# Gated delta-rule layer, sliding-window attention with sinks, two convolutional FFNs

A Trainium2 kernel in Tile, and a series of changes to it. Each change is traced through the code, then its result is given.

The kernel runs a gated delta-rule layer over 512 tokens in four chunks of 128, then an FFN, sliding-window attention and a second FFN. `ORDER` interleaves the delta-rule jobs of four head groups through priorities: projections, key products, a triangular solve passed through the DRAM tiles `nd` and `td`, and a chunk-by-chunk state scan. Large projections split fp32 operands into a high and a low part and accumulate three matmuls per K tile in PSUM, while ScalarE and VectorE drain the banks. SBUF rows and pairs share a few tags with fixed slot counts, and later stages reuse the tags of earlier ones through `ROLES` and `YROLE`. No semaphore is written by hand: dependencies between tile accesses, DRAM tiles included, order the engines and the DMAs.

## The inputs

The reference program's inputs, by name, type and shape:

~~~text
x: float32 [1, 512, 1024]
a_norm_w: float32 [1, 1024]
a_w_in: float32 [1, 1024, 6176]
a_conv_w: float32 [1, 4, 4096]
a_a_log: float32 [1, 16]
a_dt_bias: float32 [1, 16]
a_out_norm_w: float32 [1, 128]
a_w_out: float32 [1, 2048, 1024]
kv_norm_w: float32 [1024]
w_kv: float32 [1024, 512]
b_norm_w: float32 [1, 1024]
b_w_q: float32 [1, 1024, 1024]
b_sinks: float32 [1, 16]
b_w_o: float32 [1, 1024, 1024]
rel_bias_table: float32 [32, 16]
ffn_norm_w: float32 [2, 1024]
ffn_w_up: float32 [2, 1024, 5632]
ffn_conv_w: float32 [2, 3, 5632]
ffn_conv_b: float32 [2, 5632]
ffn_w_down: float32 [2, 2816, 1024]
final_norm_w: float32 [1024]
~~~

## The kernel

This version passes the check below.

~~~python
from contextlib import ExitStack
import concourse.bass as bass
import concourse.tile as tile
from concourse import mybir
from concourse.masks import make_identity
from concourse._compat import with_exitstack
F32 = mybir.dt.float32
F32R = mybir.dt.float32r
BF16 = mybir.dt.bfloat16
AF = mybir.ActivationFunctionType
ALU = mybir.AluOpType
AX = mybir.AxisListType
PSUM = bass.MemoryType.PSUM
DRAM = bass.MemoryType.DRAM
P = 128
T = 512
NC = T // P
D = 1024
KD = D // P
EPS = 1e-6
NEG = -1e30
HQK = 8
HV = 16
DFF = 2816
NF = DFF // P
ORDER = [
    "K1 B P0 P1 I0 I1 V0 I2 I3 T1 Q0 Q1 A1 A0 V1 R T0 V2 V3 L0 L1 C0 C1 C2 C3",
    "K0 K1 B n P0 P1 I0 I1 I2 I3 Q0 Q1 R z z z z V2 A1 T0 T1 A0 V0 V1 z V3 L0 L1 g g g C0 C1 C2 C3",
    "K0 K1 B P0 P1 I0 n I1 I2 g I3 Q0 Q1 z R z z A0 A1 T0 V0 V1 V2 V3 T1 L0 g g g g L1 C0 C1 C2 C3 z",
    "K0 K1 B n P0 P1 I0 I1 I2 z I3 Q0 Q1 R A1 z z A0 T0 V0 V1 V2 T1 V3 L0 L1 g g g g C0 C1 C2 C3 N",
    "z g z z z g g g",
]
SHIFT = {"R": 6, "B": -28, "g": -40, "K": -1, "N": 7, "C": -2, "P": -3}
@with_exitstack
def kernel_body(
    ctx: ExitStack,
    tc: tile.TileContext,
    x,
    a_norm_w,
    a_w_in,
    a_conv_w,
    a_a_log,
    a_dt_bias,
    a_out_norm_w,
    a_w_out,
    kv_norm_w,
    w_kv,
    b_norm_w,
    b_w_q,
    b_sinks,
    b_w_o,
    rel_bias_table,
    ffn_norm_w,
    ffn_w_up,
    ffn_conv_w,
    ffn_conv_b,
    ffn_w_down,
    final_norm_w,
    onehot,
    out,
):
    nc = tc.nc
    V, S, G, PE, SP = nc.vector, nc.scalar, nc.gpsimd, nc.tensor, nc.sync
    cp = ctx.enter_context(tc.tile_pool(name="const", bufs=1))
    dp = ctx.enter_context(tc.tile_pool(name="scratch", bufs=1, space=DRAM))
    cnt = [0]
    def nm(s):
        cnt[0] += 1
        return f"{s}_{cnt[0]}"
    wpool = ctx.enter_context(tc.tile_pool(name="weights", bufs=1, side="right"))
    psum = ctx.enter_context(tc.tile_pool(name="ps", bufs=1, space=PSUM))
    BANKS = {"d": 3, "g": 2, "s": 2, "p": 1}
    main = ctx.enter_context(tc.tile_pool(name="main", bufs=1))
    PAIRS = {"sy": 4, "nt": 2, "kT": 2, "qT": 2, "at": 2, "ktok": 2, "vt": 2, "pz": 2, "m32": 1}
    ROWS = {
        "xh": 8,
        "xl": 8,
        "acc": 2,
        "sz": 2,
        "va": 2,
        "dt": 4,
        "ol": 1,
        "zl": 1,
        "rq": 2,
        "S": 2,
        "us": 1,
        "o": 2,
        "p6s": 1,
        "gr": 1,
    }
    def row(tag, dt=F32, n=T):
        return main.tile([P, n], dt, tag=tag, bufs=ROWS[tag], name=nm(tag))
    def pair(tag, dt=F32):
        return main.tile([P, 2, T], dt, tag=tag, bufs=PAIRS[tag], name=nm(tag))
    def bank(tag):
        return psum.tile([P, T], F32, tag=tag, bufs=BANKS[tag], name=nm(tag))
    def const(shape, dt=F32, s="c"):
        return cp.tile(list(shape), dt, name=nm(s))
    def load_stage(w, r0, kt, c0):
        st = wpool.tile([P, 8, 256], F32, tag="stage", bufs=2, name=nm("stage"))
        SP.dma_start(
            st[:, :kt, :],
            w[r0 : r0 + kt * P, c0 : c0 + 256].rearrange("(k p) c -> p k c", p=P),
        )
        return st
    def cast(st, kt, half, m=P):
        hi = wpool.tile([P, 8, P], F32R, tag="whi", bufs=3, name=nm("whi"))
        lo = wpool.tile([P, 8, P], F32R, tag="wlo", bufs=3, name=nm("wlo"))
        src = st[:, :kt, half * P : half * P + m]
        S.copy(hi[:, :kt, :m], src)
        V.tensor_tensor(lo[:, :kt, :m], src, hi[:, :kt, :m].bitcast(F32), op=ALU.subtract)
        return hi, lo
    def mm3(ps, w, kt, xh, xl, first=True, last=True, m=P):
        hi, lo = w
        for k in range(kt):
            PE.matmul(ps, hi[:, k, :m], xh[k], start=first and k == 0, stop=False)
            PE.matmul(ps, hi[:, k, :m], xl[k][:], start=False, stop=False)
            PE.matmul(ps, lo[:, k, :m], xh[k], start=False, stop=last and k == kt - 1)
    def split(src, hi, lo):
        S.copy(hi[:], src)
        V.tensor_tensor(lo[:], src, hi[:].bitcast(F32), op=ALU.subtract)
    def split_scaled(src, col, hi, lo):
        S.activation(hi[:], src, AF.Identity, scale=col)
        V.scalar_tensor_tensor(lo[:], src, col, hi[:].bitcast(F32), op0=ALU.mult, op1=ALU.subtract)
    xs = []
    for c in range(NC):
        xt = main.tile([P, D], F32, tag="sy", bufs=4, name=nm("xt"))
        SP.dma_start(xt[:], x[0, c * P : (c + 1) * P, :])
        xs.append(xt)
    win = a_w_in[0]
    first = wpool.tile([P, 8, 256], F32, tag="stage", bufs=2, name=nm("stage"))
    for i in range(2):
        cs = slice(HQK * P + i * P, HQK * P + (i + 1) * P)
        SP.dma_start(first[:, :, i * P : (i + 1) * P], win[:, cs].rearrange("(k p) c -> p k c", p=P))
    held_stage = {HQK * P: first}
    ident = const([P, P], s="ident")
    make_identity(nc, ident[:])
    identr = const([P, P], F32R, s="identr")
    S.copy(identr[:], ident[:])
    ones = const([P, P], s="ones")
    V.memset(ones[:], 1.0)
    epsc = const([P, 1], s="eps")
    V.memset(epsc[:], EPS)
    onec = ones[:, 0:1]
    warm = const([P, 1], s="warm")
    S.activation(warm[:], epsc[:], AF.Sqrt)
    def columns(parts, n, s, q=SP):
        st = row("acc", n=P)
        r = 0
        for ap in parts:
            k = ap.shape[0]
            q.dma_start(st[r : r + k, :], ap)
            r += k
        ps = bank("g")
        PE.transpose(ps[:, :n], st[:n, :], ident[:n, :n])
        t = const([P, n], s=s)
        V.tensor_copy(t[:], ps[:, :n])
        return t
    norm_c = columns(
        [
            a_norm_w.rearrange("a (r c) -> (a r) c", c=P),
            ffn_norm_w.rearrange("a (r c) -> (a r) c", c=P),
            kv_norm_w.rearrange("(r c) -> r c", c=P),
            b_norm_w.rearrange("a (r c) -> (a r) c", c=P),
            ffn_conv_b.rearrange("a (r c) -> (a r) c", c=P),
        ],
        128,
        "normc",
        q=S,
    )
    NA, NFFN, NKV, NB, CB = 0, 8, 24, 32, 40
    for c in range(NC):
        junk = main.tile([P, D], F32, tag="nt", bufs=2, name=nm("junk"))
        r = const([P, 1], s="rx")
        S.activation(junk[:], xs[c], AF.Square, accum_out=r[:])
        S.activation(r[:], r[:], AF.Sqrt, bias=epsc[:, 0:1], scale=1.0 / D)
        V.reciprocal(r[:], r[:])
        V.tensor_scalar(xs[c][:], xs[c][:], r[:, 0:1], None, op0=ALU.mult)
    xh, xl = [], []
    for k in range(KD):
        ps = bank("g") if k % 2 else bank("s")
        for c in range(NC):
            PE.transpose(ps[:, c * P : (c + 1) * P], xs[c][:, k * P : (k + 1) * P], ident[:])
        h, l = row("xh", F32R), row("xl", F32R)
        split_scaled(ps[:], norm_c[:, NA + k : NA + k + 1], h, l)
        xh.append(h)
        xl.append(l)
    cw_c = columns([a_conv_w[0].rearrange("j (r c) -> (j r) c", c=P)], 128, "cwc")
    def conv_silu(ps, t, o):
        acc = row("acc")
        S.activation(acc[:], ps[:], AF.Identity, scale=cw_c[:, 96 + t : 97 + t])
        for d in range(1, 4):
            col = cw_c[:, 32 * (3 - d) + t : 32 * (3 - d) + t + 1]
            V.scalar_tensor_tensor(acc[:, d:], ps[:, : T - d], col, acc[:, d:], op0=ALU.mult, op1=ALU.add)
        S.activation(o, acc[:], AF.Silu)
        return o
    st = [{} for _ in range(4)]
    def project(c0, i):
        if c0 not in held_stage:
            held_stage[c0] = load_stage(win, 0, 8, c0)
        ps = bank("d")
        mm3(ps[:], cast(held_stage[c0], 8, i), KD, xh, xl)
        return ps
    def key_proj(g, i):
        if i == 0:
            st[g]["k"] = pair("kT")
        conv_silu(project(HQK * P + 256 * g, i), 8 + 2 * g + i, st[g]["k"][:, i, :])
    key_proj(0, 0)
    QKV = 2 * HQK * P + HV * P
    gst = wpool.tile([P, 8, 256], F32, tag="stage", bufs=2, name=nm("gst"))
    G.memset(gst[:, :, 0:48], 0.0)
    c_b = QKV + HV * P
    S.dma_start(gst[:, :, 0:16], win[:, c_b : c_b + 16].rearrange("(k p) c -> p k c", p=P))
    S.dma_start(gst[:, :, 32:48], win[:, c_b + 16 : c_b + 32].rearrange("(k p) c -> p k c", p=P))
    gw = cast(gst, KD, 0, m=48)
    gps = bank("d")
    mm3(gps[:48, :], gw, KD, xh, xl, m=48)
    gp16 = const([48, 2], s="gp16")
    SP.dma_start(gp16[32:48, 0:1], a_a_log.rearrange("a h -> h a"))
    SP.dma_start(gp16[32:48, 1:2], a_dt_bias.rearrange("a h -> h a"))
    nega = const([48, 1], s="nega")
    S.activation(nega[32:48, :], gp16[32:48, 0:1], AF.Exp)
    V.tensor_scalar(nega[32:48, :], nega[32:48, :], -1.0, None, op0=ALU.mult)
    R = row("sz")
    G.memset(R[0:80, :], 0.0)
    dtb = gp16[32:48, 1:2]
    sp_a = row("va")
    S.activation(R[0:16, :], gps[0:16, :], AF.Sigmoid)
    S.activation(sp_a[32:48, :], gps[32:48, :], AF.Abs, bias=dtb)
    S.activation(sp_a[32:48, :], sp_a[32:48, :], AF.Exp, scale=-1.0)
    S.activation(sp_a[32:48, :], sp_a[32:48, :], AF.Ln, bias=ones[32:48, 0:1])
    sp_r = row("va")
    S.activation(sp_r[32:48, :], gps[32:48, :], AF.Relu, bias=dtb)
    V.tensor_tensor(sp_a[32:48, :], sp_a[32:48, :], sp_r[32:48, :], op=ALU.add)
    V.tensor_scalar(sp_r[32:48, :], sp_a[32:48, :], nega[32:48, 0:1], None, op0=ALU.mult)
    for c in range(NC):
        cs = slice(c * P, (c + 1) * P)
        V.tensor_tensor_scan(R[32:48, cs], ones[32:48, 0:P], sp_r[32:48, cs], 0.0, op0=ALU.mult, op1=ALU.add)
    for c in range(NC):
        cs = slice(c * P, (c + 1) * P)
        V.tensor_scalar(
            R[64:80, cs], R[32:48, cs], -1.0, R[32:48, c * P + P - 1 : c * P + P], op0=ALU.mult, op1=ALU.add
        )
    gr = row("gr", F32R)[0:48, :]
    G.memset(gr.bitcast(F32), 0.0)
    S.copy(gr[0:16, :], R[32:48, :])
    ghi2 = row("sz", F32R)
    S.copy(ghi2[32:48, :], R[32:48, :])
    V.tensor_tensor(gr[32:48, :], R[32:48, :], ghi2[32:48, :].bitcast(F32), op=ALU.subtract)
    sk = const([48, 16], s="sk")
    G.memset(sk[:], 0.0)
    G.affine_select(sk[:], sk[:], pattern=[[-1, 16]], compare_op=ALU.not_equal, fill=1.0, base=0, channel_multiplier=1)
    G.affine_select(sk[:], sk[:], pattern=[[-1, 16]], compare_op=ALU.not_equal, fill=1.0, base=-32, channel_multiplier=1)
    skr = const([48, 16], F32R, s="skr")
    S.copy(skr[:], sk[:])
    mneg = row("acc", n=P)
    G.memset(mneg[:], 0.0)
    G.affine_select(
        mneg[:],
        mneg[:],
        pattern=[[1, P]],
        compare_op=ALU.is_ge,
        fill=-(2.0**100),
        base=0,
        channel_multiplier=-1,
    )
    mnegr = const([P, P], F32R, s="mnegr")
    S.copy(mnegr[:], mneg[:])
    gtp = bank("g")
    for c in range(NC):
        PE.transpose(gtp[:, c * 80 : c * 80 + 80], R[0:80, c * P : (c + 1) * P], ident[0:80, 0:80])
    gt = const([P, NC, 80], s="gt")
    S.copy(gt[:], gtp[:, 0 : NC * 80].rearrange("p (c r) -> p c r", c=NC))
    def hc(ap):
        return ap.rearrange("p c h -> p h c")
    beta_t, gc_t, gd_t = hc(gt[:, :, 0:16]), hc(gt[:, :, 32:48]), hc(gt[:, :, 64:80])
    ngc = const([P, 16, NC], s="ngc")
    V.tensor_scalar(ngc[:], gc_t, -1.0, None, op0=ALU.mult)
    egc = const([P, 16, NC], s="egc")
    S.activation(egc[:], gc_t, AF.Exp)
    negegc = const([P, 16, NC], s="negegc")
    V.tensor_scalar(negegc[:], egc[:], -1.0, None, op0=ALU.mult)
    egd = const([P, 16, NC], s="egd")
    S.activation(egd[:], gd_t, AF.Exp)
    gl16 = const([P, 16, NC], s="gl16")
    V.tensor_tensor(gl16[:], gc_t, gd_t, op=ALU.add)
    egl = const([P, 16, NC], s="egl")
    S.activation(egl[:], gl16[:], AF.Exp)
    Xg = main.tile([P, 4, T], F32, tag="Xg", bufs=1, name="Xg")
    G.memset(Xg[:], 0.0)
    pz = [pair("pz")[:, 0, 0:256] for _ in range(2)]
    tmp6 = row("p6s")
    sso = const([P, 16, NC], s="sso")
    f_c = const([P, 16, NC], s="fc")
    sse = const([P, 2, 8, NC], s="sse")
    nk = const([P, 8, NC], s="nk")
    rk2 = const([P, 8, NC], s="rk2")
    brk = const([P, 16, NC], s="brk")
    kap = const([P, 16, NC], s="kap")
    nd = dp.tile([4, 4, NC, 4, 32, 32], F32, name="nd")
    td = dp.tile([4, 4, NC, 4, 32, 32], F32, name="td")
    od = dp.tile([4, P, NC, T], F32, name="od")
    zd = dp.tile([HV, P, T], F32, name="zd")
    yd = dp.tile([HV, P, T], F32, name="yd")
    fconv_rows = ffn_conv_w.rearrange("l j (r c) -> l (j r) c", c=P)
    onw_c = columns(
        [
            fconv_rows[0, 128:132, :],
            fconv_rows[1, 128:132, :],
            a_out_norm_w,
            final_norm_w.rearrange("(r c) -> r c", c=P),
        ],
        17,
        "onwc",
    )
    fcw = [columns([fconv_rows[l, 0:128, :]], 128, "fcw") for l in range(2)]
    def key_norms(g):
        pr = slice(2 * g, 2 * g + 2)
        st[g]["kk"] = pair("m32")
        for i in range(2):
            kT = st[g]["k"][:, i, :]
            ps = bank("g")
            for c in range(NC):
                cs = slice(c * P, (c + 1) * P)
                PE.matmul(ps[:, cs], kT[:, cs], kT[:, cs], start=True, stop=True)
            S.copy(st[g]["kk"][:, i, :], ps[:])
            diag = row("va")
            d3 = diag[:].rearrange("p (c t) -> p c t", c=NC)
            V.tensor_tensor(
                d3,
                ps[:].rearrange("p (c t) -> p c t", c=NC),
                ident[:].unsqueeze(1).to_broadcast([P, NC, P]),
                op=ALU.mult,
            )
            V.tensor_reduce(sse[:, 0, 2 * g + i, :], d3, axis=AX.X, op=ALU.add)
        V.tensor_scalar(sse[:, 0, pr, :], sse[:, 0, pr, :], EPS, None, op0=ALU.add)
        V.reciprocal(rk2[:, pr, :], sse[:, 0, pr, :])
        S.activation(nk[:, pr, :], sse[:, 0, pr, :], AF.Sqrt)
        for i in range(2):
            hs = slice(4 * g + 2 * i, 4 * g + 2 * i + 2)
            V.tensor_tensor(
                brk[:, hs, :],
                beta_t[:, hs, :],
                rk2[:, 2 * g + i : 2 * g + i + 1, :].to_broadcast([P, 2, NC]),
                op=ALU.mult,
            )
            V.tensor_tensor(kap[:, hs, :], brk[:, hs, :], egd[:, hs, :], op=ALU.mult)
    def key_products(g, i):
        st[g]["nt", i] = pair("nt")
        for j in range(2):
            hh = 2 * i + j
            h = 4 * g + hh
            ps = bank("g")
            PE.matmul(ps[:], skr[:, h : h + 1].to_broadcast([48, P]), gr, start=True, stop=False)
            PE.matmul(
                ps[:].rearrange("p (c t) -> p c t", c=NC),
                identr[:],
                mnegr[:].unsqueeze(1).to_broadcast([P, NC, P]),
                start=False,
                stop=True,
            )
            dt = row("dt")
            for c in range(NC):
                cs = slice(c * P, (c + 1) * P)
                S.activation(dt[:, cs], ps[:, cs], AF.Exp, bias=ngc[:, h, c : c + 1])
            d3 = dt[:].rearrange("p (c t) -> p c t", c=NC)
            V.tensor_tensor(d3, d3, brk[:, h, :].unsqueeze(2).to_broadcast([P, NC, P]), op=ALU.mult)
            nt = st[g]["nt", i][:, j, :]
            V.tensor_tensor(nt, st[g]["kk"][:, i, :], dt[:], op=ALU.mult)
            for b in range(4):
                bs = slice(32 * b, 32 * b + 32)
                SP.dma_start(
                    nd[g, hh, :, b, :, :].rearrange("n s c -> s n c"),
                    nt[bs, :].rearrange("p (n c) -> p n c", n=NC)[:, :, bs],
                )
            st[g]["dt", hh] = dt
    def query_proj(g, i):
        if i == 0:
            st[g]["q"] = pair("qT")
        conv_silu(project(256 * g, i), 2 * g + i, st[g]["q"][:, i, :])
    def query_norms(g):
        for i in range(2):
            ps = bank("g")
            junk = row("va")
            for c in range(NC):
                cs = slice(c * P, (c + 1) * P)
                PE.transpose(ps[:, cs], st[g]["q"][:, i, cs], ident[:])
                S.activation(junk[:, cs], ps[:, cs], AF.Square, accum_out=sse[:, 1, 2 * g + i, c : c + 1])
        pr = slice(2 * g, 2 * g + 2)
        V.tensor_scalar(sse[:, 1, pr, :], sse[:, 1, pr, :], EPS, None, op0=ALU.add)
    def query_products(g, i):
        pq = bank("g")
        for c in range(NC):
            cs = slice(c * P, (c + 1) * P)
            PE.matmul(pq[:, cs], st[g]["k"][:, i, cs], st[g]["q"][:, i, cs], start=True, stop=True)
        at = pair("at")
        for j in range(2):
            V.tensor_tensor(at[:, j, :], pq[:], st[g]["dt", 2 * i + j][:], op=ALU.mult)
            st[g]["at", 2 * i + j] = at[:, j, :]
    def key_tokens(g, i):
        ps = bank("g")
        for c in range(NC):
            cs = slice(c * P, (c + 1) * P)
            PE.transpose(ps[:, cs], st[g]["k"][:, i, cs], ident[:])
        kt = pair("ktok")
        for j in range(2):
            V.tensor_tensor(
                kt[:, j, :].rearrange("p (c t) -> p c t", c=NC),
                ps[:].rearrange("p (c t) -> p c t", c=NC),
                kap[:, 4 * g + 2 * i + j, :].unsqueeze(2).to_broadcast([P, NC, P]),
                op=ALU.mult,
            )
            st[g]["kt", 2 * i + j] = kt[:, j, :]
    def value_proj(g, hh):
        i, j = hh // 2, hh % 2
        v = row("va")
        conv_silu(project(2 * HQK * P + 512 * g + 256 * i, j), 16 + 4 * g + hh, v[:])
        if j == 0:
            st[g]["vt", i] = pair("vt")
        ps = bank("g")
        for c in range(NC):
            cs = slice(c * P, (c + 1) * P)
            PE.transpose(ps[:, cs], v[:, cs], ident[:])
        vt = st[g]["vt", i][:, j, :]
        for c in range(NC):
            cs = slice(c * P, (c + 1) * P)
            S.activation(vt[:, cs], ps[:, cs], AF.Copy, scale=nk[:, 2 * g + i, c : c + 1])
        st[g]["v", hh] = vt
    def solve(g, part):
        if part == 0:
            N = main.tile([64, 32, 32], F32, tag="sy", bufs=4, name=nm("sN"))
            Tm = main.tile([64, 32, 32], F32, tag="sy", bufs=4, name=nm("sT"))
            st[g]["N"], st[g]["T"] = N, Tm
            SP.dma_start(N[:], nd[g].rearrange("h n b s c -> (h n b) s c"))
            tf = Tm[:].rearrange("p a b -> p (a b)")
            G.memset(tf, 0.0)
            G.memset(tf[:, 0:1024:33], 1.0)
        N, Tm = st[g]["N"], st[g]["T"]
        for s in range(8 * part, min(8 * part + 8, 31)):
            n, m = 31 - s, s + 1
            tv = tmp6[0:64, : n * m].rearrange("p (a b) -> p a b", a=n)
            V.tensor_tensor(
                tv,
                N[:, s, s + 1 : 32].unsqueeze(2).to_broadcast([64, n, m]),
                Tm[:, s : s + 1, 0:m].to_broadcast([64, n, m]),
                op=ALU.mult,
            )
            V.tensor_tensor(Tm[:, s + 1 : 32, 0:m], Tm[:, s + 1 : 32, 0:m], tv, op=ALU.subtract)
        if part < 3:
            return
        SP.dma_start(td[g].rearrange("h n b s c -> (h n b) s c"), Tm[:])
        for b in range(4):
            bs = slice(32 * b, 32 * b + 32)
            SP.dma_start(
                Xg[bs, :, :].rearrange("p h (n j) -> p (h n) j", n=NC)[:, :, bs],
                td[g, :, :, b, :, :].rearrange("h n c j -> c (h n) j"),
            )
    def levels(g, pr):
        Yt = pair("sy")
        X = Xg[:, 2 * pr : 2 * pr + 2, :]
        V.transpose(Yt[:].rearrange("p h t -> p (h t)"), X.rearrange("p h t -> p (h t)"))
        y4 = Yt[:].rearrange("p h (n j) -> p (h n) j", n=NC)
        x4 = X.rearrange("p h (n j) -> p (h n) j", n=NC)
        n4 = st[g]["nt", pr][:].rearrange("p h (n j) -> p (h n) j", n=NC)
        z = pz[pr]
        p1, p2 = bank("s"), bank("p")
        for c in range(8):
            PE.matmul(p1[32:64, 32 * c : 32 * c + 32], n4[0:32, c, 32:64], x4[0:32, c, 0:32], start=True, stop=True)
        for c in range(8):
            PE.matmul(
                p2[96:128, 32 * c : 32 * c + 32], n4[64:96, c, 96:128], x4[64:96, c, 64:96], start=True, stop=True
            )
        S.copy(z[32:64, :], p1[32:64, 0:256])
        S.copy(z[96:128, :], p2[96:128, 0:256])
        p3, p4 = bank("s"), bank("p")
        for c in range(8):
            PE.matmul(
                p3[32:64, 32 * c : 32 * c + 32], y4[32:64, c, 32:64], z[32:64, 32 * c : 32 * c + 32], start=True, stop=True
            )
        for c in range(8):
            PE.matmul(
                p3[0:32, 32 * c : 32 * c + 32], z[32:64, 32 * c : 32 * c + 32], y4[32:64, c, 32:64], start=True, stop=True
            )
        for c in range(8):
            PE.matmul(
                p4[64:96, 32 * c : 32 * c + 32], z[96:128, 32 * c : 32 * c + 32], y4[96:128, c, 96:128], start=True, stop=True
            )
        blocks = lambda ps, r: ps[r : r + 32, 0:256].rearrange("p (n j) -> p n j", n=8)
        V.tensor_scalar(x4[32:64, :, 0:32], blocks(p3, 32), -1.0, None, op0=ALU.mult)
        V.tensor_scalar(y4[0:32, :, 32:64], blocks(p3, 0), -1.0, None, op0=ALU.mult)
        V.tensor_scalar(y4[64:96, :, 96:128], blocks(p4, 64), -1.0, None, op0=ALU.mult)
        p6 = bank("p")
        for c in range(8):
            PE.matmul(
                p6[64:128, 64 * c : 64 * c + 64], n4[0:64, c, 64:128], x4[0:64, c, 0:64], start=True, stop=True
            )
        p6s = tmp6
        S.copy(p6s[64:128, :], p6[64:128, :])
        p7 = bank("s")
        for c in range(8):
            PE.matmul(
                p7[0:64, 64 * c : 64 * c + 64],
                p6s[64:128, 64 * c : 64 * c + 64],
                y4[64:128, c, 64:128],
                start=True,
                stop=True,
            )
        yb = y4[0:64, :, 64:128]
        V.tensor_tensor(yb, yb, p7[0:64, :].rearrange("p (n j) -> p n j", n=8), op=ALU.subtract)
        st[g]["y", 2 * pr], st[g]["y", 2 * pr + 1] = Yt[:, 0, :], Yt[:, 1, :]
        G.memset(x4[32:64, :, 0:32], 0.0)
    def scan(g, c):
        w = st[g]
        S0 = w.get("S")
        cs = slice(c * P, (c + 1) * P)
        hj = [(h, slice(h * P, (h + 1) * P)) for h in range(4)]
        if c > 0:
            kS, qS = bank("s"), bank("s")
            for x, t in ((kS, w["k"]), (qS, w["q"])):
                for i in range(2):
                    si = slice(256 * i, 256 * i + 256)
                    PE.matmul(x[:, si], t[:, i, cs], S0[:, si], start=True, stop=True)
            rr, qe = row("rq"), row("rq")
            for h, js in hj:
                V.scalar_tensor_tensor(
                    rr[:, js],
                    kS[:, js],
                    negegc[:, 4 * g + h, c : c + 1],
                    w["v", h][:, cs],
                    op0=ALU.mult,
                    op1=ALU.add,
                )
            for h, js in hj:
                S.activation(qe[:, js], qS[:, js], AF.Copy, scale=egc[:, 4 * g + h, c : c + 1])
        pu = bank("s")
        for h, js in hj:
            PE.matmul(
                pu[:, js], w["y", h][:, cs], rr[:, js] if c > 0 else w["v", h][:, cs], start=True, stop=True
            )
        us = row("us")
        S.copy(us[:], pu[:])
        if c < NC - 1:
            pS = bank("p")
            for h, js in hj:
                PE.matmul(pS[:, js], w["kt", h][:, cs], us[:, js], start=True, stop=True)
            sn = row("S")
            if c == 0:
                V.tensor_copy(sn[:], pS[:])
            else:
                for h, js in hj:
                    V.scalar_tensor_tensor(
                        sn[:, js],
                        S0[:, js],
                        egl[:, 4 * g + h, c : c + 1],
                        pS[:, js],
                        op0=ALU.mult,
                        op1=ALU.add,
                    )
            w["S"] = sn
        po = bank("s")
        for h, js in hj:
            PE.matmul(po[:, js], w["at", h][:, cs], us[:, js], start=True, stop=True)
        ot = row("o")
        if c > 0:
            V.tensor_tensor(ot[:], qe[:], po[:], op=ALU.add)
        else:
            V.tensor_copy(ot[:], po[:])
        junk = qe if c > 0 else row("rq")
        for h, js in hj:
            S.activation(junk[:, js], ot[:, js], AF.Square, accum_out=sso[:, 4 * g + h, c : c + 1])
        SP.dma_start(od[g, :, c, :], ot[:])
    def out_norms(g):
        hs = slice(4 * g, 4 * g + 4)
        fs = f_c[:, hs, :].rearrange("p (i j) c -> p i j c", i=2)
        V.tensor_scalar(f_c[:, hs, :], sso[:, hs, :], 1.0 / P, None, op0=ALU.mult)
        for j in range(2):
            V.scalar_tensor_tensor(
                fs[:, :, j, :],
                sse[:, 1, 2 * g : 2 * g + 2, :],
                P * EPS,
                fs[:, :, j, :],
                op0=ALU.mult,
                op1=ALU.add,
            )
        S.activation(f_c[:, hs, :], f_c[:, hs, :], AF.Sqrt)
        V.reciprocal(f_c[:, hs, :], f_c[:, hs, :])
    def gate_proj(h):
        ps = project(QKV + 256 * (h // 2), h % 2)
        sz = row("sz")
        S.activation(sz[:], ps[:], AF.Silu)
        SP.dma_start(zd[h], sz[:])
    def gate(h):
        ot, y = (row("ol"), row("zl")) if h < 12 else (row("dt"), row("va"))
        o3 = ot[:].rearrange("p (c e) -> p c e", c=NC)
        j = h % 4
        SP.dma_start(o3, od[h // 4, :, :, j * P : (j + 1) * P])
        SP.dma_start(y[:], zd[h])
        for c in range(NC):
            cs = slice(c * P, (c + 1) * P)
            S.activation(ot[:, cs], ot[:, cs], AF.Copy, scale=f_c[:, h, c : c + 1])
        pt = bank("g")
        for c in range(NC):
            PE.transpose(pt[:, c * P : (c + 1) * P], ot[:, c * P : (c + 1) * P], ident[:])
        V.scalar_tensor_tensor(y[:], pt[:], onw_c[:, 8:9], y[:], op0=ALU.mult, op1=ALU.mult)
        SP.dma_start(yd[h], y[:])
    rb = dp.tile([16, 384], F32, name="rb")
    sink = const([P, 16], s="sink")
    nsink = const([P, 16], s="nsink")
    def bias_rows():
        SP.dma_start(sink[:], b_sinks[0:1, :].to_broadcast([P, 16]))
        V.tensor_scalar(nsink[:], sink[:], -1.0, None, op0=ALU.mult)
        oh_t = row("gr")
        SP.dma_start(oh_t[0:32, 0:P], onehot)
        SP.dma_start(oh_t[0:32, P : P + 16], rel_bias_table)
        rp = bank("g")
        PE.matmul(rp[0:16, 0:P], oh_t[0:32, P : P + 16], oh_t[0:32, 0:P], start=True, stop=True)
        rv = row("zl")
        V.memset(rv[0:16, 0:384], NEG)
        V.tensor_copy(rv[0:16, P - 1 : 2 * P - 1], rp[0:16, 0:P])
        SP.dma_start(rb[:], rv[0:16, 0:384])
    JOBS = {
        "K": key_proj,
        "P": key_products,
        "I": solve,
        "Q": query_proj,
        "A": query_products,
        "T": key_tokens,
        "V": value_proj,
        "L": levels,
        "C": scan,
        "B": key_norms,
        "R": query_norms,
        "N": out_norms,
    }
    heads = {"z": 0, "g": 0}
    base = tc.cur_priority
    pos = 0
    for i, line in enumerate(ORDER):
        for word in line.split():
            a, n = word[0], [int(d) for d in word[1:]]
            pos += 1
            target = base + 1000 * (100 + pos + SHIFT.get(a, 0))
            with tc.high_priority(tc.cur_priority - target):
                if a in heads:
                    (gate_proj if a == "z" else gate)(heads[a])
                    heads[a] += 1
                elif a.isupper():
                    JOBS[a](i, *n)
                else:
                    JOBS[a.upper()](i - 1, *n)
    ctx.enter_context(tc.high_priority(tc.cur_priority - base - 1000000))
    ROLES = {
        "xh": ["xh"],
        "xl": ["xl"],
        "hsq": ["acc"],
        "sum": ["ol"],
        "pT": ["acc", "acc", "ol"],
        "u": ["sz", "sz", "zl"],
        "ga": ["dt"],
        "va": ["va"],
        "rstd": ["p6s"],
        "qh": ["rq"],
        "ql": ["S"],
    }
    YROLE = ["kT", "qT", "nt", "nt", "sy", "sy", "kT", "qT", "sy", "sy", "at", "at", "ktok", "ktok", "vt", "vt"]
    turn = {}
    def nxt(role, tags):
        turn[role] = turn.get(role, -1) + 1
        return tags[turn[role] % len(tags)]
    def r2(role, dt=F32):
        return row(nxt(role, ROLES[role]), dt)
    def wide(role):
        return pair(nxt("wide", YROLE), F32R)
    yh, yl = [], []
    for h2 in range(HV // 2):
        a, b = wide("G"), wide("L")
        for j in range(2):
            yr = r2("u")
            SP.dma_start(yr[:], yd[2 * h2 + j])
            split(yr[:], a[:, j, :], b[:, j, :])
            yh.append(a[:, j, :])
            yl.append(b[:, j, :])
    h4 = main.tile([P, 4, T], F32, tag="Xg", bufs=1, name="h4")
    h22 = [pair("pz") for _ in range(2)]
    hT = [h4[:, m, :] for m in range(4)] + [h22[m // 2][:, m % 2, :] for m in range(4)]
    for m in range(KD):
        xr = r2("hsq")
        x3 = xr[:].rearrange("p (c e) -> p c e", c=NC)
        SP.dma_start(x3, x[0, :, m * P : (m + 1) * P].rearrange("(c p) e -> p c e", p=P))
        pt = bank("g")
        for c in range(NC):
            PE.transpose(pt[:, c * P : (c + 1) * P], x3[:, c, :], ident[:])
        S.copy(hT[m], pt[:])
    for m2 in range(KD // 2):
        sts = [load_stage(a_w_out[0], 1024 * u, 8, 256 * m2) for u in range(2)]
        for j in range(2):
            m = 2 * m2 + j
            ps = bank("d")
            for u in range(2):
                w = cast(sts[u], 8, j)
                mm3(ps[:], w, 8, yh[8 * u : 8 * u + 8], yl[8 * u : 8 * u + 8], first=u == 0, last=u == 1)
            V.tensor_tensor(hT[m], hT[m], ps[:], op=ALU.add)
    def rstd_cols(h):
        acc = None
        for k in range(KD):
            sq = r2("sum" if acc is None else "hsq")
            S.activation(sq[:], h[k], AF.Square)
            if acc is None:
                acc = sq
            else:
                V.tensor_tensor(acc[:], acc[:], sq[:], op=ALU.add)
        ps = bank("g")
        for c in range(NC):
            PE.matmul(ps[:, c : c + 1], acc[:, c * P : (c + 1) * P], onec, start=True, stop=True)
        rt = const([P, NC], s="rt")
        S.activation(rt[:], ps[:, 0:NC], AF.Sqrt, bias=epsc[:, 0:1], scale=1.0 / D)
        V.reciprocal(rt[:], rt[:])
        return rt
    def rstd_rows(h):
        rt = rstd_cols(h)
        dg = r2("sum")
        V.tensor_tensor(
            dg[:].rearrange("p (c t) -> p c t", c=NC),
            ident[:].unsqueeze(1).to_broadcast([P, NC, P]),
            rt[:].unsqueeze(2).to_broadcast([P, NC, P]),
            op=ALU.mult,
        )
        ps = bank("g")
        PE.matmul(ps[:], ones[:], dg[:], start=True, stop=True)
        r = r2("rstd")
        S.copy(r[:], ps[:])
        return r
    def normed(h, off):
        xh, xl = [], []
        for k in range(KD):
            a, b = r2("xh", F32R), r2("xl", F32R)
            split_scaled(h[k], norm_c[:, off + k : off + k + 1], a, b)
            xh.append(a)
            xl.append(b)
        return xh, xl
    def ffn(l, h, last=False):
        wup, wdn = ffn_w_up[l], ffn_w_down[l]
        uh, ul = normed(h, NFFN + 8 * l)
        rs = rstd_rows(h)
        def tap(j, t):
            i = j * 2 * NF + t
            return fcw[l][:, i : i + 1] if i < 128 else onw_c[:, 4 * l + i - 128 : 4 * l + i - 127]
        def up(w, t, tag):
            ps = bank("d")
            mm3(ps[:], w, KD, uh, ul)
            u = r2("u")
            V.tensor_tensor(u[:], ps[:], rs[:], op=ALU.mult)
            acc = r2(tag)
            b = CB + 2 * NF * l + t
            S.activation(acc[:], u[:], AF.Identity, bias=norm_c[:, b : b + 1], scale=tap(2, t))
            for d in (1, 2):
                V.scalar_tensor_tensor(
                    acc[:, d:], u[:, : T - d], tap(2 - d, t), acc[:, d:], op0=ALU.mult, op1=ALU.add
                )
            return acc
        for t0, t1 in ((0, 12), (12, 22)):
            gh, gl = [], []
            for t in range(t0, t1, 2):
                if l == 0 and t == 6:
                    bias_rows()
                sg = load_stage(wup, 0, 8, t * P)
                sv = load_stage(wup, 0, 8, DFF + t * P)
                gp, lp = wide("G"), wide("L")
                for j in range(2):
                    a = up(cast(sg, 8, j), t + j, "ga")
                    S.activation(a[:], a[:], AF.Silu)
                    b = up(cast(sv, 8, j), NF + t + j, "va")
                    V.tensor_tensor(b[:], a[:], b[:], op=ALU.mult)
                    split(b[:], gp[:, j, :], lp[:, j, :])
                    gh.append(gp[:, j, :])
                    gl.append(lp[:, j, :])
            ku = (t1 - t0) // 2
            for m2 in range(KD // 2):
                sts = [load_stage(wdn, (t0 + u * ku) * P, ku, 256 * m2) for u in range(2)]
                for j in range(2):
                    m = 2 * m2 + j
                    ws = [cast(sts[u], ku, j) for u in range(2)]
                    if last and t1 == NF and m == KD - 1:
                        final(h, lambda ps, ts, u: down(ps, ws, ku, gh, gl, ts, u))
                        continue
                    ps = bank("d")
                    for u in range(2):
                        down(ps[:], ws, ku, gh, gl, slice(0, T), u)
                    V.tensor_tensor(h[m], h[m], ps[:], op=ALU.add)
    def down(ps, ws, ku, gh, gl, ts, u):
        us = slice(u * ku, u * ku + ku)
        a, b = [t[:, ts] for t in gh[us]], [t[:, ts] for t in gl[us]]
        mm3(ps, ws[u], ku, a, b, first=u == 0, last=u == 1)
    def final(h, last_down):
        hw, acc = [], None
        for k in range(KD):
            t = r2("xh")
            hw.append(t)
            if k == KD - 1:
                break
            V.tensor_scalar(t[:], h[k], onw_c[:, 9 + k : 10 + k], None, op0=ALU.mult)
            sq = r2("sum" if acc is None else "hsq")
            S.activation(sq[:], h[k], AF.Square)
            if acc is None:
                acc = sq
            else:
                V.tensor_tensor(acc[:], acc[:], sq[:], op=ALU.add)
        def turned(hf, c, tag):
            pt = bank(tag)
            for k in range(4):
                PE.transpose(pt[:, k * P : (k + 1) * P], hw[4 * hf + k][:, c * P : (c + 1) * P], ident[:])
            return pt
        halves = [bank("d") for _ in range(2)]
        S.activation(warm[:], acc[:, 0:1], AF.Sqrt)
        front = [turned(0, c, t) for c, t in enumerate(["s", "s", "p", "g"])]
        h7, w7 = h[KD - 1], hw[KD - 1]
        sq7 = r2("hsq")
        rt = const([P, NC], s="rt")
        ts = [slice(0, 256), slice(256, 512)]
        def finish(u):
            cs = slice(2 * u, 2 * u + 2)
            S.activation(sq7[:, ts[u]], h7[:, ts[u]], AF.Square)
            V.tensor_scalar(w7[:, ts[u]], h7[:, ts[u]], onw_c[:, 16:17], None, op0=ALU.mult)
            V.tensor_tensor(acc[:, ts[u]], acc[:, ts[u]], sq7[:, ts[u]], op=ALU.add)
            back = [turned(1, 2 * u, "d"), turned(1, 2 * u + 1, "s" if u else "d")]
            ps = bank("g")
            for c in (2 * u, 2 * u + 1):
                PE.matmul(ps[:, c : c + 1], acc[:, c * P : (c + 1) * P], onec, start=True, stop=True)
            S.activation(rt[:, cs], ps[:, cs], AF.Sqrt, bias=epsc[:, 0:1], scale=1.0 / D)
            V.reciprocal(rt[:, cs], rt[:, cs])
            for c in (2 * u, 2 * u + 1):
                for hf, pt in enumerate((front[c], back[c % 2])):
                    y = r2("xl")
                    if hf:
                        S.activation(y[:], pt[:], AF.Copy, scale=rt[:, c : c + 1])
                    else:
                        V.tensor_scalar(y[:], pt[:], rt[:, c : c + 1], None, op0=ALU.mult)
                    SP.dma_start(out[0, c * P : (c + 1) * P, hf * T : (hf + 1) * T], y[:])
        def add(u):
            V.tensor_tensor(h7[:, ts[u]], h7[:, ts[u]], halves[u][:, 0:256], op=ALU.add)
        last_down(halves[0][:, 0:256], ts[0], 0)
        last_down(halves[0][:, 0:256], ts[0], 1)
        add(0)
        last_down(halves[1][:, 0:256], ts[1], 0)
        finish(0)
        last_down(halves[1][:, 0:256], ts[1], 1)
        add(1)
        finish(1)
    Vp = main.tile([P, NC, 256], F32, tag="m32", bufs=1, name="Vp")
    def attention(h):
        toep = rb[:]
        kbh = [wide("G") for g in range(4)]
        kbl = [wide("L") for g in range(4)]
        for a, b in zip(kbh, kbl):
            for t in (a, b):
                G.memset(t[0:64, 1, :].bitcast(F32), 0.0)
                G.memset(t[64:128, 0, :].bitcast(F32), 0.0)
        kxh, kxl = normed(h, NKV)
        rs = rstd_rows(h)
        for kv in range(2):
            st = load_stage(w_kv, 0, 8, 256 * kv)
            for i in range(2):
                ps = bank("d")
                mm3(ps[:], cast(st, 8, i), KD, kxh, kxl)
                f = r2("va")
                V.tensor_tensor(f[:], ps[:], rs[:], op=ALU.mult)
                if kv == 0:
                    for j in range(2):
                        g = 2 * i + j
                        src = f[64 * j : 64 * j + 64, :]
                        near, far = (slice(0, 64), slice(64, 128)) if j == 0 else (slice(64, 128), slice(0, 64))
                        hn_, hf_ = kbh[g][near, j, :], kbh[g][far, 1 - j, :]
                        S.copy(hn_, src)
                        S.copy(hf_, src)
                        V.tensor_tensor(kbl[g][near, j, :], src, hn_.bitcast(F32), op=ALU.subtract)
                        V.tensor_tensor(kbl[g][far, 1 - j, :], src, hn_.bitcast(F32), op=ALU.subtract)
                else:
                    pt = bank("g")
                    for c in range(NC):
                        PE.transpose(pt[:, c * P : (c + 1) * P], f[:, c * P : (c + 1) * P], ident[:])
                    S.copy(Vp[:, :, i * P : (i + 1) * P], pt[:].rearrange("p (c e) -> p c e", c=NC))
        qxh, qxl = normed(h, NB)
        stq = {}
        def query(p):
            if p % 2 == 0:
                stq[p // 2] = load_stage(b_w_q[0], 0, 8, 128 * p)
            bt = r2("u")
            b3 = bt[:].rearrange("p (j k) -> p j k", j=2)
            shifted = bass.AP(toep.tensor, toep.offset + 2 * p * 384, [[1, P], [384, 2], [1, 256]])
            SP.dma_start(b3, shifted)
            ps = bank("d")
            mm3(ps[:], cast(stq[p // 2], 8, p % 2), KD, qxh, qxl)
            qf = r2("va")
            V.scalar_tensor_tensor(qf[:], ps[:], 0.125, rs[:], op0=ALU.mult, op1=ALU.mult)
            qh, ql = r2("qh", F32R), r2("ql", F32R)
            split(qf[:], qh, ql)
            return qh, ql, b3
        def attend(p, qh, ql, b3):
            g = p // 2
            po = bank("p")
            for n in range(NC):
                ns = slice(n * P, (n + 1) * P)
                k0 = max(n - 1, 0) * P
                W = (n + 1) * P - k0
                sc = bank("s")
                s3 = sc[:, 0 : 2 * W].rearrange("p (j k) -> p j k", j=2)
                PE.matmul(s3, qh[:, ns], kbh[g][:, :, k0 : k0 + W], start=True, stop=False)
                PE.matmul(s3, qh[:, ns], kbl[g][:, :, k0 : k0 + W], start=False, stop=False)
                PE.matmul(s3, ql[:, ns], kbh[g][:, :, k0 : k0 + W], start=False, stop=True)
                e = r2("ga")
                e3 = e[:, 0 : 2 * W].rearrange("p (j k) -> p j k", j=2)
                V.tensor_tensor(e3, s3, b3[:, :, W - 1 :: -1], op=ALU.add)
                sm = cp.tile([P, 8], F32, tag="sm", bufs=6, name=nm("sm"))
                mx, ngm, den, es = sm[:, 0:2], sm[:, 2:4], sm[:, 4:6], sm[:, 6:8]
                V.tensor_reduce(mx, e3, axis=AX.X, op=ALU.max)
                V.scalar_tensor_tensor(ngm, mx, -1.0, nsink[:, 2 * p : 2 * p + 2], op0=ALU.mult, op1=ALU.min)
                V.tensor_tensor(es, sink[:, 2 * p : 2 * p + 2], ngm, op=ALU.add)
                S.activation(es, es, AF.Exp)
                for j in range(2):
                    S.activation(e3[:, j, :], e3[:, j, :], AF.Exp, bias=ngm[:, j : j + 1], accum_out=den[:, j : j + 1])
                V.tensor_tensor(den, den, es, op=ALU.add)
                V.reciprocal(den, den)
                for j in range(2):
                    if j == 1:
                        S.activation(e3[:, j, :], e3[:, j, :], AF.Copy, scale=den[:, j : j + 1])
                    else:
                        V.tensor_scalar(e3[:, j, :], e3[:, j, :], den[:, j : j + 1], None, op0=ALU.mult)
                pt = bank("g")
                nt = 2 * W // P
                for b in range(nt):
                    bs = slice(b * P, (b + 1) * P)
                    PE.transpose(pt[:, bs], e[:, bs], ident[:])
                pT = r2("pT")
                S.copy(pT[:, 0 : 2 * W], pt[:, 0 : 2 * W])
                for b in range(nt):
                    j, kb = b // (nt // 2), b % (nt // 2)
                    PE.matmul(
                        po[64 * j : 64 * j + 64, ns],
                        Vp[:, k0 // P + kb, 64 * g : 64 * g + 64],
                        pT[:, b * P : (b + 1) * P],
                        start=kb == 0,
                        stop=kb == nt // 2 - 1,
                    )
            if p % 2 == 0:
                at[:] = [wide("G"), wide("L")]
            a, b = at[0][:, p % 2, :], at[1][:, p % 2, :]
            split(po[:], a, b)
            return a, b
        ah, al, at = [], [], []
        qs = [query(0), query(1)]
        for p in range(8):
            a, b = attend(p, *qs[p])
            ah.append(a)
            al.append(b)
            if p + 2 < 8:
                qs.append(query(p + 2))
        for m2 in range(KD // 2):
            st = load_stage(b_w_o[0], 0, 8, 256 * m2)
            for j in range(2):
                m = 2 * m2 + j
                ps = bank("d")
                mm3(ps[:], cast(st, 8, j), KD, ah, al)
                V.tensor_tensor(h[m], h[m], ps[:], op=ALU.add)
    ffn(0, hT)
    attention(hT)
    ffn(1, hT, last=True)
_INS = [
    "x",
    "a_norm_w",
    "a_w_in",
    "a_conv_w",
    "a_a_log",
    "a_dt_bias",
    "a_out_norm_w",
    "a_w_out",
    "kv_norm_w",
    "w_kv",
    "b_norm_w",
    "b_w_q",
    "b_sinks",
    "b_w_o",
    "rel_bias_table",
    "ffn_norm_w",
    "ffn_w_up",
    "ffn_conv_w",
    "ffn_conv_b",
    "ffn_w_down",
    "final_norm_w",
]
_OUTS = [((1, T, D), "float32")]
_STARTS = list(range(16)) + [16, 19, 21, 24, 27, 31, 35, 40, 46, 52, 59, 67, 77, 87, 99, 113, 128]
def kernel(**inputs):
    import numpy as _np
    import concourse.bacc as _bacc
    import concourse.tile as _tile
    from concourse import mybir as _mybir
    from concourse.bass_utils import run_bass_kernel_spmd as _run
    nc = _bacc.Bacc("TRN2", target_bir_lowering=False, num_devices=1)
    onehot = _np.zeros((32, P), _np.float32)
    for b in range(32):
        for d in range(_STARTS[b], _STARTS[b + 1]):
            onehot[b, d] = 1.0
    arrays, args = {}, []
    for name in _INS + ["onehot"]:
        a = onehot if name == "onehot" else _np.ascontiguousarray(inputs[name])
        arrays[f"in_{name}_dram"] = a
        args.append(nc.dram_tensor(f"in_{name}_dram", a.shape, _mybir.dt.from_np(a.dtype), kind="ExternalInput").ap())
    for i, (shape, dtype) in enumerate(_OUTS):
        dt = _mybir.dt.from_np(_np.dtype(dtype))
        args.append(nc.dram_tensor(f"out_{i}_dram", shape, dt, kind="ExternalOutput").ap())
    with _tile.TileContext(nc) as tc:
        kernel_body(tc, *args)
    r = _run(nc, [arrays], core_ids=[0])
    return r.results[0]["out_0_dram"]
~~~

## The check

Each version is built for the chip and then run in the instruction-level simulator with its race detector on. The run must end, and the outputs must be finite and agree with the reference within bounds. A version can fail by a data race (a PSUM bank conflict among them), a semaphore race, a deadlock, NaN or inf, wrong values, a read of memory that it has not written, or a refusal by the build. The simulator fills memory that was never written with NaN and refuses most reads of bytes that still belong to an earlier tile. Tile gives a tile its slot at its first write; tiles of one tag take their slots in the order in which the code first writes them, while other ready work may be reordered; a deadlock over slots is found when the kernel is built.

## Change 1, to the kernel above

~~~diff
--- before.py
+++ after.py
@@ -241,17 +241,17 @@
         V.tensor_scalar(
             R[64:80, cs], R[32:48, cs], -1.0, R[32:48, c * P + P - 1 : c * P + P], op0=ALU.mult, op1=ALU.add
         )
-    gr = row("gr", F32R)[0:48, :]
+    gr = row("gr", F32R)[:, :]
     G.memset(gr.bitcast(F32), 0.0)
     S.copy(gr[0:16, :], R[32:48, :])
     ghi2 = row("sz", F32R)
     S.copy(ghi2[32:48, :], R[32:48, :])
     V.tensor_tensor(gr[32:48, :], R[32:48, :], ghi2[32:48, :].bitcast(F32), op=ALU.subtract)
-    sk = const([48, 16], s="sk")
+    sk = const([P, 16], s="sk")
     G.memset(sk[:], 0.0)
     G.affine_select(sk[:], sk[:], pattern=[[-1, 16]], compare_op=ALU.not_equal, fill=1.0, base=0, channel_multiplier=1)
     G.affine_select(sk[:], sk[:], pattern=[[-1, 16]], compare_op=ALU.not_equal, fill=1.0, base=-32, channel_multiplier=1)
-    skr = const([48, 16], F32R, s="skr")
+    skr = const([P, 16], F32R, s="skr")
     S.copy(skr[:], sk[:])
     mneg = row("acc", n=P)
     G.memset(mneg[:], 0.0)
@@ -351,7 +351,7 @@
             hh = 2 * i + j
             h = 4 * g + hh
             ps = bank("g")
-            PE.matmul(ps[:], skr[:, h : h + 1].to_broadcast([48, P]), gr, start=True, stop=False)
+            PE.matmul(ps[:], skr[:, h : h + 1].to_broadcast([P, P]), gr, start=True, stop=False)
             PE.matmul(
                 ps[:].rearrange("p (c t) -> p c t", c=NC),
                 identr[:],
@@ -603,7 +603,7 @@
             PE.transpose(pt[:, c * P : (c + 1) * P], ot[:, c * P : (c + 1) * P], ident[:])
         V.scalar_tensor_tensor(y[:], pt[:], onw_c[:, 8:9], y[:], op0=ALU.mult, op1=ALU.mult)
         SP.dma_start(yd[h], y[:])
-    rb = dp.tile([16, 384], F32, name="rb")
+    rb = dp.tile([16, P, 257], F32, name="rb")
     sink = const([P, 16], s="sink")
     nsink = const([P, 16], s="nsink")
     def bias_rows():
@@ -614,10 +614,12 @@
         SP.dma_start(oh_t[0:32, P : P + 16], rel_bias_table)
         rp = bank("g")
         PE.matmul(rp[0:16, 0:P], oh_t[0:32, P : P + 16], oh_t[0:32, 0:P], start=True, stop=True)
-        rv = row("zl")
-        V.memset(rv[0:16, 0:384], NEG)
-        V.tensor_copy(rv[0:16, P - 1 : 2 * P - 1], rp[0:16, 0:P])
-        SP.dma_start(rb[:], rv[0:16, 0:384])
+        V.memset(oh_t[0:16, 144:401], NEG)
+        V.tensor_copy(oh_t[0:16, 145 : 145 + P], rp[0:16, 0:P])
+        for u in range(4):
+            G.dma_start(
+                rb[:, 32 * u : 32 * u + 32, :], oh_t[0:16, 144:401].unsqueeze(1).to_broadcast([16, 32, 257])
+            )
     JOBS = {
         "K": key_proj,
         "P": key_products,
@@ -848,7 +850,7 @@
         finish(1)
     Vp = main.tile([P, NC, 256], F32, tag="m32", bufs=1, name="Vp")
     def attention(h):
-        toep = rb[:]
+        toep = rb[:].rearrange("h r w -> h (r w)")[:, 0 : P * 256].rearrange("h (q w) -> q h w", w=256)
         kbh = [wide("G") for g in range(4)]
         kbl = [wide("L") for g in range(4)]
         for a, b in zip(kbh, kbl):
@@ -886,8 +888,7 @@
                 stq[p // 2] = load_stage(b_w_q[0], 0, 8, 128 * p)
             bt = r2("u")
             b3 = bt[:].rearrange("p (j k) -> p j k", j=2)
-            shifted = bass.AP(toep.tensor, toep.offset + 2 * p * 384, [[1, P], [384, 2], [1, 256]])
-            SP.dma_start(b3, shifted)
+            SP.dma_start(b3, toep[:, 2 * p : 2 * p + 2, 0:256])
             ps = bank("d")
             mm3(ps[:], cast(stq[p // 2], 8, p % 2), KD, qxh, qxl)
             qf = r2("va")
@@ -909,7 +910,7 @@
                 PE.matmul(s3, ql[:, ns], kbh[g][:, :, k0 : k0 + W], start=False, stop=True)
                 e = r2("ga")
                 e3 = e[:, 0 : 2 * W].rearrange("p (j k) -> p j k", j=2)
-                V.tensor_tensor(e3, s3, b3[:, :, W - 1 :: -1], op=ALU.add)
+                V.tensor_tensor(e3, s3, b3[:, :, 256 - W : 256], op=ALU.add)
                 sm = cp.tile([P, 8], F32, tag="sm", bufs=6, name=nm("sm"))
                 mx, ngm, den, es = sm[:, 0:2], sm[:, 2:4], sm[:, 4:6], sm[:, 6:8]
                 V.tensor_reduce(mx, e3, axis=AX.X, op=ALU.max)
@@ -999,7 +1000,7 @@
     onehot = _np.zeros((32, P), _np.float32)
     for b in range(32):
         for d in range(_STARTS[b], _STARTS[b + 1]):
-            onehot[b, d] = 1.0
+            onehot[b, P - 1 - d] = 1.0
     arrays, args = {}, []
     for name in _INS + ["onehot"]:
         a = onehot if name == "onehot" else _np.ascontiguousarray(inputs[name])
~~~

The decay-mask matmul now contracts 128 partitions of `skr` and `gr`, and `rb` holds replicated 257-wide reversed bias rows, read at pitch 256. Two things are to be checked: whether rows 48 to 127 of `gr` and `skr` are written and add zero, and whether `toep[q, h, w]` is the bias for distance 128+q-w, or `NEG` outside 0 to 127.

`G.memset(gr.bitcast(F32), 0.0)` now covers 128 rows of `gr`; later writes fill rows 0–15 and 32–47. `sk` is zeroed over 128 rows, and its two selects place 1.0 where `p - j` or `p - j - 32` is 0 with `j` at most 15, so the last such row is 47. `S.copy(skr[:], sk[:])` writes all 128 rows. Rows 48–127 therefore add written zero times written zero.

With the reversed `onehot`, `rp[h, c]` is the bias for distance 127-c. Copied to column 145 of a `NEG` run that starts at 144, it makes element k of the 257 hold distance 128-k for k from 1 to 128, and `NEG` elsewhere. Four DMAs of 32 rows fill all 128·257 = 32896 elements per head; the view reads 32768, and both go through `rb`, so the reads wait.

Offset 256q+w equals 257q+(w-q). For w ≥ q, k is w-q, distance 128+q-w. For w < q, k is 257+w-q, at least 130, which is `NEG`, while the distance exceeds 128. Slicing `256 - W : 256` gives q-j at W = 128 and 128+q-j at W = 256.

Verdict: it passes the check.

Result: the version passed the check.

## Change 2, on top of change 1

~~~diff
--- before.py
+++ after.py
@@ -241,17 +241,17 @@
         V.tensor_scalar(
             R[64:80, cs], R[32:48, cs], -1.0, R[32:48, c * P + P - 1 : c * P + P], op0=ALU.mult, op1=ALU.add
         )
-    gr = row("gr", F32R)[:, :]
+    gr = row("gr", F32R)[0:48, :]
     G.memset(gr.bitcast(F32), 0.0)
     S.copy(gr[0:16, :], R[32:48, :])
     ghi2 = row("sz", F32R)
     S.copy(ghi2[32:48, :], R[32:48, :])
     V.tensor_tensor(gr[32:48, :], R[32:48, :], ghi2[32:48, :].bitcast(F32), op=ALU.subtract)
-    sk = const([P, 16], s="sk")
+    sk = const([48, 16], s="sk")
     G.memset(sk[:], 0.0)
     G.affine_select(sk[:], sk[:], pattern=[[-1, 16]], compare_op=ALU.not_equal, fill=1.0, base=0, channel_multiplier=1)
     G.affine_select(sk[:], sk[:], pattern=[[-1, 16]], compare_op=ALU.not_equal, fill=1.0, base=-32, channel_multiplier=1)
-    skr = const([P, 16], F32R, s="skr")
+    skr = const([48, 16], F32R, s="skr")
     S.copy(skr[:], sk[:])
     mneg = row("acc", n=P)
     G.memset(mneg[:], 0.0)
@@ -351,7 +351,7 @@
             hh = 2 * i + j
             h = 4 * g + hh
             ps = bank("g")
-            PE.matmul(ps[:], skr[:, h : h + 1].to_broadcast([P, P]), gr, start=True, stop=False)
+            PE.matmul(ps[:], skr[:, h : h + 1].to_broadcast([48, P]), gr, start=True, stop=False)
             PE.matmul(
                 ps[:].rearrange("p (c t) -> p c t", c=NC),
                 identr[:],
~~~

The views and constants `gr`, `sk` and `skr` go back from 128 to 48 partitions, as does the broadcast in `key_products`, while the new `rb` layout stays. Two things are to be checked: whether `skr` and `gr` enter the matmul with the same 48 written partitions, and whether `oh_t`, which shares tag `gr`, still reads only what it has written.

`gr` is a 48-row view of a 128-row tile. `G.memset(gr.bitcast(F32), 0.0)` writes those 48 rows, then the high parts go to rows 0–15 and the low parts to rows 32–47, leaving rows 16–31 at zero. `sk` and `skr` are both `[48, 16]`, so `S.copy(skr[:], sk[:])` pairs 48 rows with 48. The matmul takes `to_broadcast([48, P])` against 48 rows of `gr`. Column `h` of `skr` holds 1.0 in rows `h` and `32 + h`, so every output row is `gr[h] + gr[32 + h]`, from written rows only.

`oh_t` is a fresh `row("gr")` in the tag's single slot. `bias_rows` is called inside `ffn(0, hT)`, after all sixteen `key_products` matmuls that read `gr` are in the code, and its first write waits for the release of the earlier tile. It writes rows 0–31 of columns 0–143 and rows 0–15 of columns 144–400. The matmul reads rows 0–31 of columns 0–143, and the four DMAs read `oh_t[0:16, 144:401]`. Each read lies inside those writes, and none depends on how many rows `gr` used.

Verdict: it passes the check.

Result: the version passed the check.

## Change 3, on top of change 1

~~~diff
--- before.py
+++ after.py
@@ -364,6 +364,9 @@
                 cs = slice(c * P, (c + 1) * P)
                 S.activation(dt[:, cs], ps[:, cs], AF.Exp, bias=ngc[:, h, c : c + 1])
             d3 = dt[:].rearrange("p (c t) -> p c t", c=NC)
+            G.affine_select(
+                d3, d3, pattern=[[0, NC], [1, P]], compare_op=ALU.is_ge, fill=0.0, base=0, channel_multiplier=-1
+            )
             V.tensor_tensor(d3, d3, brk[:, h, :].unsqueeze(2).to_broadcast([P, NC, P]), op=ALU.mult)
             nt = st[g]["nt", i][:, j, :]
             V.tensor_tensor(nt, st[g]["kk"][:, i, :], dt[:], op=ALU.mult)
~~~

A GpSimd `affine_select` in place on `d3` is added in `key_products`, between the `Exp` activations and the multiplication by `brk`. Two things are to be checked: whether its pattern keeps exactly the entries of `dt` that the `mnegr` mask leaves unmasked in each chunk, and whether it is ordered after all four activations into `dt` and before the multiplication.

`mneg` starts at 0 and its select keeps entries where `t - p` is at least 0, filling the rest with `-(2.0**100)`. The matmul with `mnegr[:].unsqueeze(1).to_broadcast([P, NC, P])` adds that mask to each of the four chunks. The new select uses `pattern=[[0, NC], [1, P]]` and `channel_multiplier=-1`: the chunk index contributes 0, so its test is again `t - p` at least 0 in every chunk. Kept entries pass unchanged. Entries with t < p, whose exponent carries about -1.27e30 and so have a zero `Exp`, are filled with 0.0.

`dt` comes from `main`, an SBUF pool, so GpSimd may touch it; the Trainium skill's GPSIMD page bars that engine from PSUM. `d3` is a view of `dt`. The select reads what the four activations wrote, and `V.tensor_tensor(d3, d3, ...)` reads what the select wrote, so tracked dependencies put it between them across three engines. Each element is replaced at its own address, with no read from another partition. It opens no tile: the first write of the `dt` slot is still the first activation, and slot order stays the same.

Verdict: it passes the check.

Result: the version passed the check.
